# A change to a kernel

A Trainium2 kernel in raw Bass. Each change is traced through the code before it is run; then its result is given, and at the end why.

## The inputs

From the reference program:

~~~python
D_MODEL = 1024
BATCH = 1
SEQ = 1024
DEPTH = 1
DEC_BATCH = 8
DEC_SEQ = 1
PAST_LEN = 1024
PAGE_SIZE = 128
D_MIX = D_MODEL
RET_HEADS = 4
RET_DK = 128
RET_DV = 128
RET_QK_WIDTH = RET_HEADS * RET_DK
RET_WIDTH = RET_HEADS * RET_DV
RET_CHUNK = 128
ROPE_BASE = 10000.0
SWA_Q_HEADS = 8
SWA_KV_HEADS = 2
SWA_HD = 64
SWA_GROUP = SWA_Q_HEADS // SWA_KV_HEADS
SWA_WIDTH = SWA_Q_HEADS * SWA_HD
SWA_KV_WIDTH = SWA_KV_HEADS * SWA_HD
WINDOW = 128
SWA_BLOCK = WINDOW
IN_WIDTHS = (RET_QK_WIDTH, RET_QK_WIDTH, RET_WIDTH, RET_WIDTH, SWA_WIDTH, SWA_KV_WIDTH, SWA_KV_WIDTH)
D_IN = sum(IN_WIDTHS)
IN_SPLITS = tuple(int(v) for v in np.cumsum(IN_WIDTHS)[:-1])
PEER_HEADS = 8
PEER_N_KEYS = 128
PEER_N_EXPERTS = PEER_N_KEYS * PEER_N_KEYS
PEER_D_QUERY = 256
PEER_D_HALF = PEER_D_QUERY // 2
PEER_TOPK = 16
PEER_BLOCK = 128
RMS_EPS = 1e-6
kernel_name = "hymba_retention_swa_sink_peer_step"
_drawn_inputs = setup_inputs
def setup_inputs(seed: int = 0) -> dict:
    key = jax.random.key(seed)
    ks = jax.random.split(key, 15)
    f = jnp.float32
    nrm = lambda k, shp, sc: jax.random.normal(k, shp, f) * sc
    return {
        "x_prompt": nrm(ks[0], (BATCH, SEQ, D_MODEL), 1.0),
        "x_sample": nrm(ks[1], (DEC_BATCH, DEC_SEQ, D_MODEL), 1.0),
        "state_ret": nrm(ks[2], (DEC_BATCH, RET_HEADS, RET_DK, RET_DV), 1.0),
        "cache_swa_k": nrm(ks[3], (DEC_BATCH, WINDOW, SWA_KV_HEADS, SWA_HD), 1.0),
        "cache_swa_v": nrm(ks[4], (DEC_BATCH, WINDOW, SWA_KV_HEADS, SWA_HD), 1.0),
        "norm1_g": 1.0 + nrm(ks[5], (D_MODEL,), 0.02),
        "w_in": nrm(ks[6], (D_MODEL, D_IN), D_MODEL ** -0.5),
        "swa_sinks": nrm(ks[7], (SWA_Q_HEADS,), 0.5),
        "w_out": nrm(ks[8], (D_MIX, D_MODEL), D_MIX ** -0.5),
        "norm2_g": 1.0 + nrm(ks[9], (D_MODEL,), 0.02),
        "peer_w_q": nrm(ks[10], (D_MODEL, PEER_HEADS * PEER_D_QUERY), D_MODEL ** -0.5),
        "peer_sub_keys": nrm(ks[11], (PEER_HEADS, 2, PEER_N_KEYS, PEER_D_HALF), PEER_D_HALF ** -0.5),
        "peer_u": nrm(ks[12], (PEER_N_EXPERTS, D_MODEL), D_MODEL ** -0.5),
        "peer_v": nrm(ks[13], (PEER_N_EXPERTS, D_MODEL), PEER_HEADS ** -0.5),
        "final_g": 1.0 + nrm(ks[14], (D_MODEL,), 0.02),
    }
def setup_inputs(seed=0):
    import zlib
    import numpy as np
    out = dict(_drawn_inputs(seed))
    spreads = {}
    factors = {'swa_sinks': 30.469, 'final_g': 8.122}
    for name, (base, spread) in spreads.items():
        noise = np.random.default_rng([zlib.crc32(name.encode()), seed]).standard_normal(out[name].shape)
        drawn = base * np.exp(spread * noise) if base else spread * noise
        out[name] = __import__('jax').numpy.asarray(drawn.astype(out[name].dtype))
    for name, factor in factors.items():
        out[name] = (out[name] * factor).astype(out[name].dtype)
    return out
~~~

## The kernel

This version passes the check below. Parts that the changes do not touch are left out, as marked.

~~~python
from contextlib import ExitStack
import numpy as np
import concourse.bass as bass
from concourse import mybir
F32 = mybir.dt.float32
U32 = mybir.dt.uint32
ALU = mybir.AluOpType
ACT = mybir.ActivationFunctionType
AX = mybir.AxisListType.X
P = 128
D = 1024
KC = D // P
SEQ = 1024
NB = SEQ // P
NS = 8
NTOK = SEQ + NS
SPAD = 32
RH, HD = 4, 128
QH, KVH, SD = 8, 2, 64
GRP = QH // KVH
D_IN = 4 * RH * HD + QH * SD + 2 * KVH * SD
# ... lines 22 to 24 left out
PH, TK, NK = 8, 16, 128
NHC = 2 * PH
NSC = NHC * NK
SLOTS = PH * TK
HALF = SLOTS // 2
RING = 8
ROWW = 2 * D
HP = P // 2
PAIRS = SLOTS // 2
HPAIRS = PAIRS // 2
EDGE = 4
TICKS = SLOTS
ROUNDS = SLOTS // RING
NCH = 8
CW = D_IN // NCH
BANKS = 4
STG = 4
TILES = NB + 1
LCH = 16
LW = D_IN // LCH
LATE_TILES = [(1,)] * LCH + [(2, 3)] * LCH + [(4, 5, 6, 7, NB)] * LCH
PIECES = [(l, l % LCH, n) for l, tiles in enumerate(LATE_TILES) for n in tiles]
# ... lines 47 to 55 left out
S_SCALE = SD ** -0.5
# ... lines 57 to 61 left out
class Steps:
    def __init__(self, eng, sem):
        self.eng, self.sem, self.n = eng, sem, 0
    def did(self, ins):
        self.n += 1
        ins.then_inc(self.sem, 1)
    def sync(self):
        self.eng.wait_ge(self.sem, self.n)
END = 1 << 30
# ... lines 71 to 80 left out
    gap, at = divmod(q - EARLY, HALFWAY - EARLY)
    chunk, tile = divmod(at, 5)
    return gap * TICKS + GAP_TICKS[chunk * 4 + min(tile, 3)]
def advance(steps, due, now):
    while due <= now:
        due = next(steps, END)
    return due
def hold(eng, sem, count):
    eng.wait_ge(sem, count)
    eng.nop(nofuse=True)
def build(nc, A, out):
    ctx = ExitStack()
    with ctx:
        def sb(name, shape, dt=F32):
            return ctx.enter_context(nc.sbuf_tensor(name, shape, dt))
        def sem(name):
            return ctx.enter_context(nc.semaphore(name))
        ring = sb("ring", [P, RING * ROWW])
        keyw = sb("keyw", [P, KC, NSC])
        wo = sb("wo", [P, KC, D])
        proj = sb("proj", [P, D_IN])
        work = sb("work", [P, 2 * D])
        h = sb("h", [P, D])
        xlo = sb("xlo", [P, D])
        xhi = sb("xhi", [P, D])
        g2b = sb("g2b", [P, D])
        gfb = sb("gfb", [P, D])
# ... lines 108 to 113 left out
        ident = sb("ident", [P, P])
        fold = sb("fold", [P, HP])
# ... lines 116 to 123 left out
        mixTs = sb("mixTs", [P, KC * NS])
        ps = ctx.enter_context(nc.psum_tensor("ps", [P, 8, 512], F32))
        acc = ps[:, 0:2, :].rearrange("p a b -> p (a b)")
# ... lines 127 to 134 stand in the diff
            return ps[:, 2 + a:2 + b, :].rearrange("p a b -> p (a b)")
        row_u = [ring[:, r * ROWW:r * ROWW + D] for r in range(RING)]
        row_v = [ring[:, r * ROWW + D:(r + 1) * ROWW] for r in range(RING)]
        row = [ring[:, r * ROWW:(r + 1) * ROWW] for r in range(RING)]
        x2, xT = work[:, 0:D], work[:, D:2 * D]
        rope = qsT[:, 0:256]
        at = [0]
        def cols(n):
            at[0] += n
            return small[:, at[0] - n:at[0]]
        g1c, qdec, kdec, sinkb, iota16, merge = cols(8), cols(4), cols(4), cols(8), cols(16), cols(NS)
        ssq, rstd, mx, nmx, rs, es, rden = cols(4), cols(4), cols(8), cols(8), cols(8), cols(8), cols(8)
        hs1, hs2, fs1, fs2 = cols(1), cols(1), cols(1), cols(1)
        ssum, srec = cols(8), cols(8)
# ... lines 149 to 155 stand in the diff
                at_[0] += n
                return tensor[:, at_[0] - n:at_[0]]
            return part
        def by_k(part_):
            return part_.rearrange("p (k n) -> p k n", k=KC)
        wof = wo[:].rearrange("p k n -> p (k n)")
        part = space(ring)
        wbuf = [part(KC * CW) for _ in range(2)]
        wqT = [wbuf_[:, i * D:(i + 1) * D] for wbuf_ in wbuf for i in range(2)]
        skT, mask0 = part(NSC), part(2 * P)
# ... lines 166 to 176 stand in the diff
        w_early = [part(KC * LW) for _ in range(3)]
        xT_first = w_early[2][:, 0:D]
        part = space(wof)
        xT_late = part(4 * D + KC * SPAD)
        stg_late = [part(LW) for _ in range(STG)]
        w_late = [part(KC * LW) for _ in range(2)]
        part = space(wof)
        projs, ropes = part(D_IN), part(256)
# ... lines 185 to 192 left out
        def token_rows(n):
            return NS if n == NB else P
# ... lines 195 to 198 left out
        def tokens_T(n, k):
            if n == 0:
                return xT_first[:, k * P:(k + 1) * P]
            if n < 4:
                return xT_early[:, (n - 1) * D + k * P:(n - 1) * D + (k + 1) * P]
            return of_sample(xT_kept, k)[:, 0:NS] if n == NB else of_tile(xT_kept, n - 4, k)
        def late_T(n, k):
            return tokens_T(n, k) if n < 4 else of_tile(xT_late, n - 4, k)
        def late_w(l):
            if l < 2 * LCH:
                return w_early[l % 3], ld_late[l % 3], l // 3 + 1
            return w_late[l % 2], ld_late[l % 2], 2 * LCH // 3 + 1 + (l - 2 * LCH) // 2 + 1
# ... lines 211 to 218 stand in the diff
        ld_wo, ld_wo_first = sem("ld_wo"), sem("ld_wo_first")
# ... lines 220 to 226 stand in the diff
        dve_steps, act_steps = sem("dve_steps"), sem("act_steps")
        ld_proj, ld_res = sem("ld_proj"), sem("ld_res")
        roped, kd_ready = sem("roped"), sem("kd_ready")
# ... lines 230 to 247 left out
        sm = {n: sem("smp_" + n) for n in (
            "kw", "vw", "sel", "qT", "qT_out", "kwT", "kwT_out", "s", "s_out", "sr", "nmax", "exp", "p", "pT",
            "pT_out", "qS", "qS_out", "qSn", "mixr", "mixT", "mixT_out", "vb", "vb_used", "st", "spread", "idx8",
            "rowsx", "roped", "columns", "silu_out", "ov", "st_in", "quarters", "merge_mm", "merged", "own_kv",
            "root_in", "root_out")}
# ... lines 253 to 260 left out
        block = ctx.enter_context(nc.Block())
        def rows_of(vector, n):
            return vector.rearrange("(a n) -> a n", a=1).to_broadcast([P, n])
# ... lines 264 to 273 stand in the diff
                sp.dma_start(wbuf[c % 3].rearrange("p (a f) -> p a f", a=2),
                             A["w_in"][2 * c:2 * c + 2].rearrange("a p f -> p a f")).then_inc(ld_w[c % 3], 16)
            def load_wqT(n):
# ... lines 277 to 280 left out
                sp.dma_start(wqT[n % 4], A["wqT"][n]).then_inc(ld_wq[n % 4], 16)
            def load_late(l):
                if 2 <= l < 2 * LCH:
                    sp.wait_ge(pj_mm, NCH + (LAST_OF[l - 3] + 1 if l > 2 else 0))
                elif l >= 2 * LCH and l % (LCH // 2) >= 2:
                    sp.wait_ge(pj_mm, NCH + LAST_OF[l - 2] + 1)
                buf, landed, _ = late_w(l)
                sp.dma_start(buf, A["w_in"][l % LCH]).then_inc(landed, 16)
            def store_late(q):
                _, c, n = PIECES[q]
                rows_d = quarters_d if n == NB else proj_d[n * P:(n + 1) * P, :]
                sp.wait_ge(pj_out, NCH + q + 1)
                sp.dma_start(rows_d[:, c * LW:(c + 1) * LW], late_stage(q)).then_inc(st_pj[q % STG], 16)
            def late_stored(count):
                for i in range(STG):
                    sp.wait_ge(st_pj[i], 16 * count // STG)
            def late_loads():
# ... lines 298 to 301 left out
                for part_ in range(2):
                    l0 = 2 * LCH + part_ * LCH // 2
                    yield late_tick(FIRST_OF[l0]) - 5
                    sp.wait_ge(o_mm, 2 * part_ + 4)
# ... lines 306 to 314 left out
            def sample():
# ... lines 316 to 319 left out
                sp.dma_start(ropes[0:NS, :], A["c_rope"][SEQ:NTOK, :]).then_inc(sm["columns"], 16)
                sp.dma_start(kw, A["cache_swa_k"]).then_inc(sm["kw"], 16)
                yield SAMPLE_AT + 9
                sp.wait_ge(sm["merged"], 3)
                sp.dma_start(proj_d[SEQ:NTOK, C_KS:D_IN], projs[0:NS, C_KS:D_IN]).then_inc(sm["own_kv"], 16)
                sp.dma_start(vw, A["cache_swa_v"]).then_inc(sm["vw"], 16)
# ... lines 326 to 345 left out
                sp.dma_start(st_s, A["state_ret"]).then_inc(sm["st_in"], 16)
                sp.dma_start(sel8[0:NS, :], A["c_sel8"]).then_inc(sm["st_in"], 16)
# ... lines 348 to 354 left out
            def load_columns(b):
                late_stored({1: FIRST_TILE, 2: EARLY, 3: EARLY}.get(b, len(PIECES)))
                sp.dma_start(proj[:], proj_d[b * P:(b + 1) * P, :]).then_inc(ld_proj, 16)
                sp.dma_start(rope, A["c_rope"][b * P:(b + 1) * P, :]).then_inc(ld_proj, 16)
# ... lines 359 to 361 left out
            def load_wo(b):
# ... lines 363 to 368 left out
                elif b == 3:
                    sp.wait_ge(pj_mm, NCH + len(PIECES))
                    late_stored(len(PIECES))
                else:
                    sp.wait_ge(st_state, 16)
                sp.dma_start(wof, A["w_out"]).then_inc(ld_wo, 16)
# ... lines 375 to 389 stand in the diff
                     (mask0, A["c_wmask0"]), (rope, A["c_rope"][0:P, :])]
            loads += [(sinks64[s * QH:(s + 1) * QH, :], A["swa_sinks"].rearrange("(q a) -> q a", a=1))
# ... lines 392 to 419 stand in the diff
                    load_late(l + 3)
                store_late(q)
                if q == 8:
# ... lines 423 to 427 left out
            due = [next(loads_), next(stores_), next(sample_)]
# ... lines 429 to 455 left out
            sp.dma_start(qsT[0:NS, 0:P], A["c_spread"]).then_inc(sm["sel"], 16)
            sp.dma_start(qsT[:, P:2 * P + NS], A["c_pick"]).then_inc(sm["sel"], 16)
            sp.wait_ge(y_ready, NB)
            sp.dma_start(y_p[(NB - 1) * P:NB * P, :], xT).then_inc(st_y, 16)
# ... lines 460 to 464 left out
        def _(pool):
# ... lines 466 to 480 left out
            for hd in range(PH):
                hold(pool, used, NB * SLOTS + hd + 1)
                fetch(hd, idx8[:, hd:hd + 1])
        @block.tensor
# ... lines 485 to 506 stand in the diff
                                          wide[:, k], start=(k == 0), stop=(k == KC - 1))
                mm.then_inc(pj_mm, 1)
            late_done, mixed = [0], [0]
# ... lines 510 to 515 stand in the diff
                    pe.wait_ge(landed, 16 * count)
                if q >= 2:
                    pe.wait_ge(pj_out, NCH + q - 1)
# ... lines 519 to 521 left out
                for k in range(KC):
# ... lines 523 to 526 left out
                    else:
                        mm = nc.tensor.matmul(o, late_T(n, k), w[:, k, :], start=(k == 0), stop=(k == KC - 1))
                mm.then_inc(pj_mm, 1)
                late_done[0] = q + 1
            def late_pieces():
                for q in range(AHEAD, len(PIECES)):
# ... lines 533 to 539 stand in the diff
                    for half in range(2):
                        pe.wait_ge(keyw_out, 2 * n + half + 1)
                        for k in range(4):
                            mm = nc.tensor.matmul(acc[:, (half * 4 + k) * P:(half * 4 + k + 1) * P],
# ... lines 544 to 548 left out
            def sample():
                yield SAMPLE_AT + 4
                pe.wait_ge(sm["quarters"], 16)
                for n in range(6):
                    lo, hi = n * 512, min(D_IN, n * 512 + 512)
                    if n in (2, 4):
                        yield SAMPLE_AT + 4 + n
                        pe.wait_ge(sm["merged"], n // 2)
# ... lines 557 to 587 left out
                T(SA[0:64, 160:288], ss).then_inc(sm["sr"], 1)
                yield SAMPLE_AT + 41
                pe.wait_ge(sm["p"], 1)
                T(SA[:, 288:352], sr[0:64, :], 64).then_inc(sm["pT"], 1)
# ... lines 592 to 752 left out
            def front(b):
                yield from mixing(b)
                yield from picking(b, P, PICK_AT)
# ... lines 756 to 776 left out
            def spread_samples():
                pe.wait_ge(sm["spread"], 1)
                pe.wait_ge(sm["sel"], 32)
                spread = qsT[0:NS, 0:P]
                for n in range(2):
                    nc.tensor.matmul(F[n], spread, x2[0:NS, n * 512:(n + 1) * 512], start=True, stop=True)
# ... lines 783 to 795 stand in the diff
            for tick in range(TICKS):
                due = advance(steps, due, tick)
                key_due = advance(keys, key_due, tick)
# ... lines 799 to 801 left out
            pieces, sample_, steps = late_pieces(), sample(), fronts()
            late_due, sample_due, due = next(pieces), next(sample_), next(steps)
            for b in range(NB):
# ... lines 805 to 807 left out
                for p in range(PAIRS):
                    tick = 2 * p + 1
                    add_pair(b, p)
                    due = advance(steps, due, b * TICKS + tick)
                    late_due = advance(pieces, late_due, b * TICKS + tick)
                    sample_due = advance(sample_, sample_due, b * TICKS + tick)
                    if b == NB - 1 and p == SPREAD_PAIR:
                        due = advance(steps, due, NB * TICKS)
# ... lines 816 to 829 left out
        def _(act):
            me = Steps(act, act_steps)
            def copy(o, i, **kw_):
                return nc.scalar.activation(o, i, ACT.Copy, **kw_)
            roots = Steps(act, root_in)
            sample_roots = Steps(act, sm["root_in"])
            def root(o, of=roots, out_=root_out):
# ... lines 837 to 862 stand in the diff
                        copy(keyw[:, half * 4:half * 4 + 4, n * NK:(n + 1) * NK],
                             acc[:, half * 512:(half + 1) * 512].rearrange("p (k n) -> p k n", k=4)
                             ).then_inc(keyw_out, 1)
                        yield key_tick(2 * n + half + 1)
            def sample():
                for n in range(3):
# ... lines 869 to 875 stand in the diff
                act.wait_ge(sm["kwT"], 1)
                copy(kwT[:, 0:512], SB).then_inc(sm["kwT_out"], 1)
                nc.scalar.activation(projs[0:NS, C_G:C_G + 512], projs[0:NS, C_G:C_G + 512], ACT.Silu
# ... lines 879 to 881 left out
                copy(kwT[:, 512:1024], SB).then_inc(sm["kwT_out"], 1)
# ... lines 883 to 885 left out
                for j in range(KVH):
                    src = (SA[:, 128:160], SB[:, 0:32])[j]
                    ins = copy(sv[:, j], src.rearrange("p (s i) -> p s i", s=NS), scale=S_SCALE)
                ins.then_inc(sm["s_out"], 1)
                yield SAMPLE_AT + 36
                act.wait_ge(sm["nmax"], 1)
                nc.scalar.activation(sr[0:64, :], sr[0:64, :], ACT.Exp, bias=n64[0:64, :],
                                     accum_out=r64[0:64, :])
# ... lines 894 to 897 left out
                copy(pts, SA[:, 288:352]).then_inc(sm["pT_out"], 1)
                yield SAMPLE_AT + 47
                act.wait_ge(sm["ov"], 1)
                copy(mixTs[:, 32:64], SA[:, 352:384]).then_inc(sm["mixT_out"], 1)
                yield SAMPLE_AT + 57
                act.wait_ge(sm["qS"], 1)
                copy(osT, SA[:, 96:128]).then_inc(sm["qS_out"], 1)
# ... lines 905 to 908 left out
                copy(mixTs[:, 0:32], SA[:, 384:416]).then_inc(sm["mixT_out"], 1)
            def mixing(b):
                yield 13
                act.wait_ge(qkT_mm, b + 1)
                copy(xT, FF(0, 2)).then_inc(qkT_out, 1)
# ... lines 914 to 918 left out
                copy(qsT[:], F[2]).then_inc(qsT_out, 1)
                yield 22
                act.wait_ge(ret_mm, b + 1)
                nc.scalar.activation(x2[:, 0:512], proj[:, C_G:C_G + 512], ACT.Silu).then_inc(silu_ready, 1)
                for j in range(KVH):
                    yield 24 + 6 * j
                    act.wait_ge(sw_nmax, b * 2 + (j + 1))
                    for q in range(GRP):
                        of = swp[j][:, q * 256:(q + 1) * 256]
                        me.did(nc.scalar.activation(of, of, ACT.Exp, bias=nmx[:, j * GRP + q:j * GRP + q + 1],
                                                    accum_out=rs[:, j * GRP + q:j * GRP + q + 1]))
# ... lines 930 to 936 left out
                    for n in range(2):
                        ins = copy(swp[j][:, n * 512:(n + 1) * 512], heads_of(j)[n])
                    ins.then_inc(pT_out, 1)
# ... lines 940 to 944 left out
                copy(xT, FF(0, 2)).then_inc(mixT_out, 1)
            def picking(b, rows, at):
# ... lines 947 to 949 left out
                act.wait_ge(x2T_mm, b + 1)
                src, dst = FF(0, 2), xT
                if rows < P:
# ... lines 953 to 958 stand in the diff
                    copy(proj[0:rows, half * D:(half + 1) * D], FF(2 * half, 2 + 2 * half)[0:rows, :]
                         ).then_inc(sc_out, 1)
                for half in range(2):
                    yield at + TOPK_AT + 19 + half * HALF_TICKS
                    act.wait_ge(best_shift, b * 2 + (half + 1))
                    part_ = gates[0:rows, half * HALF:(half + 1) * HALF]
                    nc.scalar.activation(part_, part_, ACT.Exp).then_inc(best_exp, 1)
            def front(b):
                yield from mixing(b)
                yield from picking(b, P, PICK_AT)
# ... lines 969 to 974 left out
            def take_gates(b, half):
                act.wait_ge(moved[half], b * 32 + 32)
                copy(gateg[:, half], stage[:, half, :, 1]).then_inc(gates_taken, 1)
                act.wait_ge(gates_taken, b * 2 + (half + 1))
                act.nop(nofuse=True)
            def gate_diagonals(p):
                for side in range(2):
                    me.did(copy(gdiag[:, p % 2 * 2 + side], fold[:],
                                scale=gateg[:, p // HPAIRS, side, p % HPAIRS:p % HPAIRS + 1]))
            def weigh(b, p):
# ... lines 985 to 988 left out
                for side in range(2):
                    ins = copy(row_u[r + side][:, 0:HP], gdiag[:, p % 2 * 2 + side], scale=gel[:, r + side:r + side + 1])
                ins.then_inc(diags, 1)
# ... lines 992 to 997 left out
                gate_diagonals(0)
            def sum_out(b):
                act.wait_ge(x2_taken, b + 2)
# ... lines 1001 to 1018 stand in the diff
                due = advance(steps, due, tick)
                key_due = advance(keys, key_due, tick)
            for q in range(AHEAD):
                late_out(q)
                due = advance(steps, due, 83 + q * 5 // 2)
            pieces, sample_, steps = late_pieces(), sample(), fronts()
            late_due, sample_due, due = next(pieces), next(sample_), next(steps)
            for b in range(NB):
# ... lines 1027 to 1029 left out
                for p in range(PAIRS):
                    tick = 2 * p + 1
# ... lines 1032 to 1034 left out
                    due = advance(steps, due, b * TICKS + tick)
                    late_due = advance(pieces, late_due, b * TICKS + tick)
                    sample_due = advance(sample_, sample_due, b * TICKS + tick)
                    if b == NB - 1 and p == SPREAD_PAIR:
                        due = advance(steps, due, NB * TICKS)
# ... lines 1040 to 1042 left out
            copy(xT, acc).then_inc(acc_out, 1)
# ... lines 1044 to 1049 left out
        def _(v):
            me, roots = Steps(v, dve_steps), Steps(v, root_out)
            tt = nc.vector.tensor_tensor
            stt = nc.vector.scalar_tensor_tensor
            ts = nc.vector.tensor_scalar
            def tell(sem_, n=1):
                v.nop(nofuse=True).then_inc(sem_, n)
# ... lines 1057 to 1063 stand in the diff
            tell(used, RING)
            tell(keyw_out, 2)
            sample_roots = Steps(v, sm["root_out"])
            def root_begin(o, i, scale, into=root_in):
                ts(o, i, scale, EPS, ALU.mult, ALU.add).then_inc(into, 1)
            def root_end(o, of=roots):
                of.n += 1
                of.sync()
                me.did(nc.vector.reciprocal(o, o))
                me.sync()
            def root(o, i, scale):
                root_begin(o, i, scale)
# ... lines 1076 to 1089 stand in the diff
                t1 = temp[0:rows, :].rearrange("p (n c h d) -> p n c h d", n=4, c=2, h=RH)
                for n, (half, trig) in enumerate(((0, 0), (1, 1), (0, 1), (1, 0))):
                    for c in range(2):
                        me.did(tt(t1[:, n, c], qk4[:, c, :, :, half],
# ... lines 1094 to 1103 left out
            def gated_norm(rows, pj, o, sq, silu, sums, root_, silu_sem, count, done, at=0, between=(), into=root_in, of=roots):
# ... lines 1105 to 1118 left out
                v.wait_ge(silu_sem, count)
                v.nop(nofuse=True)
                me.sync()
                tt(pj[0:rows, C_MIX:C_MIX + 512], o, silu, ALU.mult).then_inc(done, 1)
            def sample():
# ... lines 1124 to 1126 left out
                v.wait_ge(sm["merged"], 3)
# ... lines 1128 to 1142 left out
                ts(n64[0:64, :], m64[0:64, :], -1.0, None, ALU.mult).then_inc(sm["nmax"], 1)
# ... lines 1144 to 1149 left out
                ts(sp64, sp64, m64[0:64, :], None, ALU.mult).then_inc(sm["p"], 1)
# ... lines 1151 to 1167 left out
                for s in range(NS):
# ... lines 1169 to 1175 left out
                    tell(sm["vb_used"])
                tell(sm["st"])
            def mixing(b, mask):
                first = b == 0
                yield 8
                if first:
                    v.wait_ge(ld_const, 16 * N_CONST)
                else:
                    v.wait_ge(st_y, b * 16)
                    v.nop(nofuse=True)
                    v.wait_ge(ld_proj, b * 32)
                    v.nop(nofuse=True)
                yield from rotate(P, proj, rope, work)
                tell(roped)
                yield 11
                tt(x2[:, 512:1024].rearrange("p (h e) -> p h e", h=RH),
                   proj[:, C_K:C_K + 512].rearrange("p (h e) -> p h e", h=RH),
                   kdec.rearrange("p (h a) -> p h a", a=1).to_broadcast([P, RH, HD]), ALU.mult).then_inc(kd_ready, 1)
                yield 17
                v.wait_ge(st_mm, b + 1)
                tt(x2[:, 0:512], F[0], dmaskT[:].rearrange("p h m -> p (h m)"), ALU.mult).then_inc(stm_ready, 1)
# ... lines 1197 to 1308 left out
            def number(b, half, rows, at):
# ... lines 1310 to 1346 left out
                for side in range(2):
                    tok = slice(side * HP, (side + 1) * HP)
                    for which, to in ((side, stage[tok, half, side]), (1 - side, moving[tok, half])):
                        heads = slice(which * 2, which * 2 + 2)
                        nc.vector.tensor_copy(to[:, 0].bitcast(U32), num[tok, which * HPAIRS:(which + 1) * HPAIRS])
                        ins = tt(to[:, 1].rearrange("p (h k) -> p h k", h=2), g3[tok, heads],
                                 srec[tok, heads].rearrange("p (h a) -> p h a", a=1).to_broadcast([HP, 2, TK]), ALU.mult)
                ins.then_inc(topk_done, 1)
            def picking(b, rows, at):
                hv, xv = h[0:rows, :], x2[0:rows, :]
                yield at + 13
                if b == 0:
                    v.wait_ge(ld_gains, 32)
# ... lines 1360 to 1371 left out
                stt(xv, hv, hs2[0:rows, :], g2b[0:rows, :], ALU.mult, ALU.mult).then_inc(x2_ready, 1)
# ... lines 1373 to 1379 left out
            def front(b, mask):
                yield from mixing(b, mask)
                yield from picking(b, P, PICK_AT)
# ... lines 1383 to 1399 left out
            def expert_dot(b, unit):
                r = unit % RING
                v.wait_ge(ld_row[r], b * (ROUNDS * 16) + (unit // RING * 16 + 16))
                ins = stt(row_u[r], row_u[r], 1.0, (xlo, xhi)[unit % 2][:], ALU.mult, ALU.mult,
                          accum_out=dot[:, r:r + 1])
                if unit % 2:
                    ins.then_inc(dots, 1)
            def block_out_begin(b):
                v.wait_ge(acc_out, b + 1)
                me.did(stt(x2, xT, 1.0, xT, ALU.mult, ALU.mult, accum_out=fs1))
                me.sync()
                root_begin(fs2, fs1, 1.0 / D)
# ... lines 1412 to 1419 stand in the diff
            for b in range(NB):
                take_over(b)
                for unit in range(SLOTS):
# ... lines 1423 to 1427 left out
                    due = advance(steps, due, b * TICKS + unit)
                    sample_due = advance(sample_, sample_due, b * TICKS + unit)
                    if b == NB - 1 and unit == 2 * SPREAD_PAIR:
                        due = advance(steps, due, NB * TICKS)
                        v.wait_ge(topk_done, NB * 2 + 2)
                        nc.vector.tensor_copy(xT[0:NS, 0:P], numbers[0:NS, :]).then_inc(sm["spread"], 1)
                    if b == NB - 1 and unit == 2 * SPREAD_PAIR + 8:
# ... lines 1435 to 1443 left out
                        nc.vector.tensor_copy(idx8[:], proj[:, 256:256 + PH]).then_inc(sm["idx8"], 1)
# ... lines 1445 to 1452 left out
            for p in range(RING // 2):
                for r in (2 * p, 2 * p + 1):
                    v.wait_ge(ld_row[r], NB * ROUNDS * 16 + 16)
                    ins = stt(row_u[r], row_u[r], 1.0, xr, ALU.mult, ALU.mult, accum_out=dot[:, r:r + 1])
                ins.then_inc(dots, 1)
            own = qsT[:, 2 * P:2 * P + NS]
            for p in range(RING // 2):
                v.wait_ge(gelus, p + 1)
                for r in (2 * p, 2 * p + 1):
                    ins = ts(row_u[r][:, 0:NS], own, gel[:, r:r + 1], proj[:, 256 + PH + r:257 + PH + r],
                             ALU.mult, ALU.mult)
                ins.then_inc(diags, 1)
# ... lines 1465 to 1472 left out
            stt(ys, ys, fs2[0:NS, :], gfb[0:NS, :], ALU.mult, ALU.mult).then_inc(y_ready, 1)
# ... lines 1474 to 1479 left out
_INS = ["x_prompt", "x_sample", "state_ret", "cache_swa_k", "cache_swa_v", "norm1_g", "swa_sinks", "w_out",
# ... lines 1481 to 1483 left out
def constants():
# ... lines 1485 to 1497 left out
    out = {
        "c_rope": np.concatenate([cos, sin, cos * K_SCALE, sin * K_SCALE], 1),
        "c_ident": np.eye(P),
        "c_fold": np.tile(np.eye(HP), (2, 1)),
# ... lines 1502 to 1504 left out
        "c_iota": np.tile(np.arange(TK), (P, 1)),
# ... lines 1506 to 1513 left out
def kernel(**inputs):
# ... lines 1515 to 1517 left out
    arrays = {n: np.ascontiguousarray(inputs[n]) for n in _INS}
    w_in = np.asarray(inputs["w_in"])
# ... lines 1520 to 1525 stand in the diff
        np.asarray(inputs["peer_sub_keys"]).transpose(3, 0, 1, 2).reshape(NK, NSC))
    arrays["peer_uv"] = np.concatenate([np.asarray(inputs["peer_u"]), np.asarray(inputs["peer_v"])], axis=1)
    for name in ("cache_swa_k", "cache_swa_v"):
        later = np.roll(np.asarray(inputs[name]), -1, axis=1)
        arrays[name] = np.ascontiguousarray(later.transpose(1, 0, 2, 3).reshape(P, NS, KVH * SD))
# ... lines 1531 to 1541 left out
~~~

## The check

Each version is built for the chip and then run in the instruction-level simulator with its race detector on. The run must end, and the outputs must be finite and agree with the reference within bounds. A version can fail by a data race, a semaphore race, a deadlock, NaN or inf, wrong values, a read of memory that it has not written, or a refusal by the build. The simulator fills memory that was never written with NaN and refuses most reads of bytes that still belong to an earlier tile.

## Change 1, to the kernel above

~~~diff
--- before.py
+++ after.py
@@ -127,8 +127,6 @@
         quarter = [ps[g * SPAD:g * SPAD + NS, 0, 0:256] for g in range(4)]
         F = [ps[:, 2 + i, :] for i in range(6)]
         SA, SB = F[5], F[4]
-        def token_bank(n):
-            return FF(4, 6) if n in (5, 7) else acc
         def heads_of(j):
             return (F[0], F[1]) if j == 0 else (F[2], F[3])
         def FF(a, b):
@@ -149,7 +147,7 @@
         dot, gel = cols(RING), cols(RING)
         qk, sinks64, m64, n64, r64, e64 = cols(4), cols(1), cols(1), cols(1), cols(1), cols(1)
         ssqs, rstds = cols(4), cols(4)
-        tok_sum, tok_root = (hs1, fs1), (hs2, fs2)
+        tok_sum, tok_root = cols(TILES), cols(TILES)
         def space(tensor):
             at_ = [0]
             def part(n):
@@ -166,11 +164,10 @@
         part = space(ring[:, RING // 2 * ROWW:RING * ROWW])
         xT_kept = part(4 * D + KC * SPAD)
         wbuf.append(part(KC * CW))
-        spare = part(D)
         wo_first = by_k(ring[:, RING // 2 * ROWW:RING * ROWW])
-        xa = [xlo[:, :], xhi[:, :], h[:, :], spare, gfb[:, :], g2b[:, :], xlo[:, :], xhi[:, :], h[:, :]]
+        token_places = [h, xlo, xhi, gfb, g2b]
+        place_of, use_of = [0, 1, 2, 3, 4, 1, 2, 1, 2], [1, 1, 1, 1, 1, 2, 2, 3, 3]
         swp = [h, proj]
-        squares = keyw[:, KC - 1, 0:D]
         part = space(wof)
         xT_early = part(3 * D)
         stg_early = [part(LW) for _ in range(STG)]
@@ -211,8 +208,9 @@
         def late_stage(q):
             return (stg_early if q < EARLY else stg_late)[q % STG]
         ld_first, ld_const, ld_skT = sem("ld_first"), sem("ld_const"), sem("ld_skT")
+        ld_g1, ld_xT_first, ld_xT_kept, ld_xT_early = sem("ld_g1"), sem("ld_xT_first"), sem("ld_xT_kept"), sem("ld_xT_early")
         ld_wq = [sem(f"ld_wq{i}") for i in range(4)]
-        ld_x = [sem(f"ld_x{i}") for i in range(6)]
+        ld_x = [sem(f"ld_x{i}") for i in range(5)]
         ld_w = [sem(f"ld_w{i}") for i in range(3)]
         ld_gains = sem("ld_gains")
         ld_late = [sem(f"ld_late{i}") for i in range(3)]
@@ -220,7 +218,7 @@
         st_xT, ld_xT, ret_taken = sem("st_xT"), sem("ld_xT"), sem("ret_taken")
         keyw_mm, keyw_out = sem("keyw_mm"), sem("keyw_out")
         root_in, root_out = sem("root_in"), sem("root_out")
-        xn_ready, xn_T, xn_out = sem("xn_ready"), sem("xn_T"), sem("xn_out")
+        counted, rstd_ready, xT_ready = sem("counted"), sem("rstd_ready"), sem("xT_ready")
         pj_mm, pj_out = sem("pj_mm"), sem("pj_out")
         st_pj = [sem(f"st_pj{i}") for i in range(STG)]
         zeroed = sem("zeroed")
@@ -264,10 +262,10 @@
         @block.sync
         def _(sp):
             def load_x(n):
-                if n >= 6:
-                    sp.wait_ge(xn_T, n - 5)
+                if n >= 5:
+                    sp.wait_ge(counted, {5: 2, 6: 3, 7: 6, 8: 7}[n])
                 src = x_s if n == NB else x_p[n * P:(n + 1) * P, :]
-                sp.dma_start(xa[n][0:token_rows(n), :], src).then_inc(ld_x[n % 6], 16)
+                sp.dma_start(token_places[place_of[n]][0:token_rows(n), :], src).then_inc(ld_x[place_of[n]], 16)
             def load_w(c):
                 if c >= 3:
                     sp.wait_ge(pj_mm, c - 2)
@@ -375,15 +373,14 @@
             def store_y(b):
                 sp.wait_ge(y_ready, b + 1)
                 sp.dma_start(y_p[b * P:(b + 1) * P, :], xT).then_inc(st_y, 16)
+            sp.dma_start(xT_first, A["xT"][0]).then_inc(ld_xT_first, 16)
+            sp.dma_start(g1c, A["norm1_g"].rearrange("(k p) -> p k", p=P), allow_slow_non_contiguous=True).then_inc(ld_g1, 16)
+            load_w(0)
             load_x(0)
-            for dst, src in [(ident[:], A["c_ident"]), (fold[:], A["c_fold"]), (g1c, A["norm1_g"].rearrange("(k p) -> p k", p=P))]:
-                sp.dma_start(dst, src, allow_slow_non_contiguous=True).then_inc(ld_first, 16)
-            load_w(0)
-            load_x(1)
             load_w(1)
-            load_x(2)
+            for dst, src in [(ident[:], A["c_ident"]), (fold[:], A["c_fold"])]:
+                sp.dma_start(dst, src).then_inc(ld_first, 16)
             load_w(2)
-            load_x(3)
             loads = [(qdec, A["c_qdec"]), (kdec, A["c_kdec"]), (iota16, A["c_iota"]), (merge, A["c_merge"]),
                      (sinkb, rows_of(A["swa_sinks"], QH)),
                      (dmaskT[:].rearrange("p h m -> p (h m)"), A["c_dmaskT"]), (wmask[:], A["c_wmask"]),
@@ -392,28 +389,38 @@
                       for s in range(NS)]
             for c in range(3, NCH):
                 load_w(c)
-                load_x(c + 1)
+            sp.dma_start(xT_kept[:, 0:4 * D].rearrange("p (n f) -> p n f", n=4),
+                         A["xT"][4:8].rearrange("n p f -> p n f")).then_inc(ld_xT_kept, 16)
+            sp.dma_start(xT_kept[:, 4 * D:], A["xT_sample"]).then_inc(ld_xT_kept, 16)
             for dst, src in loads:
                 sp.dma_start(dst, src, allow_slow_non_contiguous=True).then_inc(ld_const, 16)
             sp.dma_start(skT, A["sub_keysT"]).then_inc(ld_skT, 16)
             for n in range(4):
                 load_wqT(n)
-            for l in range(3):
-                load_late(l)
-            sp.wait_ge(xn_T, 6)
-            for dst, src in ((g2b, A["norm2_g"]), (gfb, A["final_g"])):
-                sp.dma_start(dst[:], rows_of(src, D)).then_inc(ld_gains, 16)
-            sp.wait_ge(xn_out, TILES)
+            sp.wait_ge(xT_ready, 2)
             sp.dma_start(xT_d, xT_kept).then_inc(st_xT, 16)
-            for n in range(4, 8):
+            for n in range(1, 5):
+                load_x(n)
+            for n in range(4, 6):
                 load_wqT(n)
             sp.wait_ge(st_xT, 16)
             sp.dma_start(wo_first.rearrange("p k n -> p (k n)"), A["w_out"]).then_inc(ld_wo_first, 16)
-            for n in range(8, 12):
+            sp.dma_start(xT_early.rearrange("p (n f) -> p n f", n=3), A["xT"][1:4].rearrange("n p f -> p n f")
+                         ).then_inc(ld_xT_early, 16)
+            for n in range(6, 12):
                 load_wqT(n)
+            for l in range(3):
+                load_late(l)
+            for n in range(5, 7):
+                load_x(n)
+            sp.wait_ge(counted, 5)
+            for dst, src in ((g2b, A["norm2_g"]), (gfb, A["final_g"])):
+                sp.dma_start(dst[:], rows_of(src, D)).then_inc(ld_gains, 16)
             load_residual(0)
             for n in range(12, NHC):
                 load_wqT(n)
+            for n in range(7, TILES):
+                load_x(n)
             for q in range(AHEAD):
                 l = PIECES[q][0]
                 if q == LAST_OF[l] and l + 3 < 2 * LCH:
@@ -485,22 +492,13 @@
         def _(pe):
             def T(o, i, n=P):
                 return nc.tensor.transpose(o, i, ident[0:n, 0:n])
-            pe.wait_ge(ld_first, 48)
             pe.wait_ge(zeroed, 1)
-            def token_transposes(n):
-                rows = token_rows(n)
-                pe.wait_ge(xn_ready, n + 1)
-                if n:
-                    pe.wait_ge(xn_out, n if n < 5 else n - 1)
-                for k in range(KC):
-                    t = T(token_bank(n)[:, k * P:k * P + rows], xa[n][0:rows, k * P:(k + 1) * P], rows)
-                t.then_inc(xn_T, 1)
             def project_first(c):
                 if c >= BANKS:
                     pe.wait_ge(pj_out, c - (BANKS - 1))
                 pe.wait_ge(ld_w[c % 3], 16 * (c // 3 + 1))
                 if c == 0:
-                    pe.wait_ge(xn_out, 1)
+                    pe.wait_ge(xT_ready, 1)
                 wide = wbuf[c % 3].rearrange("p (a k n) -> p k a n", a=2, k=KC)
                 for k in range(KC):
                     mm = nc.tensor.matmul(F[c % BANKS][:, 0:CW].rearrange("p (a n) -> p a n", a=2), tokens_T(0, k),
@@ -510,6 +508,8 @@
             def project_late(q):
                 l, _, n = PIECES[q]
                 buf, landed, count = late_w(l)
+                if q == 0:
+                    pe.wait_ge(xT_ready, 3)
                 if q == FIRST_OF[l]:
                     if q in (EARLY, HALFWAY):
                         pe.wait_ge(ld_xT, 16 if q == EARLY else 32)
@@ -533,7 +533,6 @@
                     yield late_tick(q)
                     project_late(q)
             def key_weights():
-                pe.wait_ge(xn_out, TILES)
                 pe.wait_ge(ld_skT, 16)
                 for n in range(NHC):
                     pe.wait_ge(ld_wq[n % 4], 16 * (n // 4 + 1))
@@ -783,13 +782,9 @@
                 nc.tensor.matmul(F[2][:, 0:P], spread, xT[0:NS, 0:P], start=True, stop=True)
                 nc.tensor.matmul(F[2][:, P:2 * P], spread, gates[0:NS, :], start=True, stop=True
                                  ).then_inc(sm["rowsx"], 1)
-            token_transposes(0)
             for c in range(NCH):
                 project_first(c)
-                if c < 3:
-                    token_transposes(c + 1)
-            for n in range(4, TILES):
-                token_transposes(n)
+            pe.wait_ge(ld_first, 32)
             pe.wait_ge(pj_out, NCH)
             steps, keys = front(0), key_weights()
             due, key_due = next(steps), key_tick(0)
@@ -837,26 +832,25 @@
                 of.n += 1
                 of.sync()
                 nc.scalar.activation(o, o, ACT.Sqrt).then_inc(out_, 1)
-            def tokens_in(n):
-                act.wait_ge(xn_T, n + 1)
-                for k in range(KC):
-                    ins = copy(tokens_T(n, k), token_bank(n)[:, k * P:k * P + token_rows(n)], scale=g1c[:, k:k + 1])
-                ins.then_inc(xn_out, 1)
             def first_out(c):
                 act.wait_ge(pj_mm, c + 1)
-                copy(proj[:, c * CW:(c + 1) * CW], F[c % BANKS][:, 0:CW]).then_inc(pj_out, 1)
+                copy(proj[:, c * CW:(c + 1) * CW], F[c % BANKS][:, 0:CW], scale=tok_root[:, 0:1]).then_inc(pj_out, 1)
             def late_out(q):
                 act.wait_ge(pj_mm, NCH + q + 1)
                 if q >= STG:
                     act.nop(nofuse=True)
                     act.wait_ge(st_pj[q % STG], 16 * (q // STG))
-                copy(late_stage(q), F[4 + q % 2][:, 0:LW]).then_inc(pj_out, 1)
+                if q == 0:
+                    act.nop(nofuse=True)
+                    hold(act, rstd_ready, 2)
+                n = PIECES[q][2]
+                scale = {} if n == NB else {"scale": tok_root[:, n:n + 1]}
+                copy(late_stage(q), F[4 + q % 2][:, 0:LW], **scale).then_inc(pj_out, 1)
             def late_pieces():
                 for q in range(AHEAD, len(PIECES)):
                     yield late_tick(q) + 4
                     late_out(q)
             def key_weights():
-                act.wait_ge(xn_ready, TILES)
                 for n in range(NHC):
                     for half in range(2):
                         act.wait_ge(keyw_mm, 2 * n + half + 1)
@@ -869,7 +863,8 @@
                     yield SAMPLE_AT + 6 + 2 * n
                     act.wait_ge(sm["merge_mm"], n + 1)
                     wide = min(D, D_IN - n * D)
-                    copy(projs[0:NS, n * D:n * D + wide], FF(4, 6)[0:NS, 0:wide]).then_inc(sm["merged"], 1)
+                    copy(projs[0:NS, n * D:n * D + wide], FF(4, 6)[0:NS, 0:wide], scale=tok_root[0:NS, NB:TILES]
+                         ).then_inc(sm["merged"], 1)
                 yield SAMPLE_AT + 17
                 act.wait_ge(sm["qT"], 1)
                 copy(sT, SA[:, 0:96]).then_inc(sm["qT_out"], 1)
@@ -953,6 +948,9 @@
                     src = src.rearrange("p (k t) -> p k t", k=KC)[:, :, 0:rows]
                     dst = dst.rearrange("p (k t) -> p k t", k=KC)[:, :, 0:rows]
                 copy(dst, src).then_inc(x2T_out, 1)
+                if b == 0:
+                    yield at + 25
+                    root(tok_root[:, 1:TILES])
                 for half in range(2):
                     yield at + 31 + half * 8
                     act.wait_ge(sc_mm, b * 4 + (2 * half + 2))
@@ -1001,18 +999,11 @@
                 act.nop(nofuse=True)
                 act.wait_ge(used, b * SLOTS + (SLOTS + RING))
                 copy(xT, acc).then_inc(acc_out, 1)
-            act.wait_ge(ld_first, 48)
-            root(tok_root[0])
-            tokens_in(0)
-            root(tok_root[1])
+            act.wait_ge(ld_first, 32)
+            root(tok_root[:, 0:1])
+            hold(act, rstd_ready, 1)
             for c in range(NCH):
                 first_out(c)
-                if c < 3:
-                    tokens_in(c + 1)
-                if c + 2 < TILES:
-                    root(tok_root[c % 2][0:token_rows(c + 2), :])
-            for n in range(4, TILES):
-                tokens_in(n)
             steps, keys = front(0), key_weights()
             due, key_due = next(steps), key_tick(0)
             for tick in range(88):
@@ -1057,7 +1048,7 @@
             me.did(nc.vector.memset(state[:], 0.0))
             me.did(nc.vector.memset(kTb[:], 0.0))
             me.did(nc.vector.memset(vprev[:], 0.0))
-            me.did(nc.vector.memset(xT_kept[:, 4 * D:4 * D + KC * SPAD], 0.0))
+            me.did(nc.vector.memset(tok_sum, 0.0))
             me.sync()
             tell(zeroed, 1)
             tell(st_y, 16)
@@ -1076,14 +1067,54 @@
                 root_end(o)
             def whole(steps):
                 return advance(steps, 0, TICKS)
-            for n in range(TILES):
-                rows = token_rows(n)
-                xv, total, root_ = xa[n][0:rows, :], tok_sum[n % 2][0:rows, :], tok_root[n % 2][0:rows, :]
-                v.wait_ge(ld_x[n % 6], n // 6 * 16 + 16)
-                me.did(stt(squares[0:rows, :], xv, 1.0, xv, ALU.mult, ALU.mult, accum_out=total))
-                me.sync()
-                root(root_, total, 1.0 / D)
-                ts(xv, xv, root_, None, ALU.mult).then_inc(xn_ready, 1)
+            def gain(tokens_):
+                across = tokens_.shape[1] // KC
+                part_ = by_k(tokens_)
+                me.did(tt(part_, part_, g1c.rearrange("p (k a) -> p k a", a=1).to_broadcast([P, KC, across]), ALU.mult))
+            def count(n):
+                rows, place = token_rows(n), place_of[n]
+                xv = token_places[place][0:rows, :]
+                v.wait_ge(ld_x[place], use_of[n] * 16)
+                me.did(stt(xv, xv, 1.0, xv, ALU.mult, ALU.mult, accum_out=tok_sum[0:rows, n:n + 1]))
+                me.sync()
+                tell(counted)
+            def tokens():
+                yield 11
+                v.wait_ge(ld_xT_kept, 32)
+                for n in range(4):
+                    gain(xT_kept[:, n * D:(n + 1) * D])
+                gain(xT_kept[:, 4 * D:])
+                me.sync()
+                tell(xT_ready)
+                for n in range(1, 5):
+                    yield 40 + n // 4
+                    count(n)
+                yield 42
+                v.wait_ge(ld_xT_early, 16)
+                for n in range(3):
+                    gain(xT_early[:, n * D:(n + 1) * D])
+                me.sync()
+                tell(xT_ready)
+                for n in range(5, 7):
+                    yield 63
+                    count(n)
+                for n in range(7, TILES):
+                    yield 67
+                    count(n)
+                yield 69
+                root_begin(tok_root[:, 1:TILES], tok_sum[:, 1:TILES], 1.0 / D)
+                yield 72
+                root_end(tok_root[:, 1:TILES])
+                tell(rstd_ready)
+            v.wait_ge(ld_g1, 16)
+            v.nop(nofuse=True)
+            v.wait_ge(ld_xT_first, 16)
+            gain(xT_first)
+            me.sync()
+            tell(xT_ready)
+            count(0)
+            root(tok_root[:, 0:1], tok_sum[:, 0:1], 1.0 / D)
+            tell(rstd_ready)
             def rotate(rows, pj, rp, temp):
                 qk4 = pj[0:rows, 0:1024].rearrange("p (c h d t) -> p c h d t", c=2, h=RH, t=2)
                 tab = rp[0:rows, :].rearrange("p (c f d) -> p c f d", c=2, f=2)
@@ -1412,8 +1443,11 @@
             def block_out_end():
                 root_end(fs2)
                 stt(xT, xT, fs2, gfb[:], ALU.mult, ALU.mult).then_inc(y_ready, 1)
-            steps = front(0, mask0)
-            due = next(steps)
+            steps, tokens_ = front(0, mask0), tokens()
+            due, token_due = next(steps), next(tokens_)
+            for tick in range(TICKS):
+                due = advance(steps, due, tick)
+                token_due = advance(tokens_, token_due, tick)
             due = advance(steps, due, TICKS)
             sample_, steps = sample(), fronts()
             sample_due, due = next(sample_), next(steps)
@@ -1520,6 +1554,11 @@
     qs = w_in[:, C_QS:C_KS].reshape(D, KVH, GRP, SD).transpose(0, 2, 1, 3).reshape(D, QH * SD)
     columns = np.concatenate([w_in[:, :C_QS], qs, w_in[:, C_KS:]], axis=1)
     arrays["w_in"] = np.ascontiguousarray(columns.reshape(KC, P, LCH, LW).transpose(2, 1, 0, 3).reshape(LCH, P, KC * LW))
+    arrays["xT"] = np.ascontiguousarray(
+        np.asarray(inputs["x_prompt"]).reshape(NB, P, KC, P).transpose(0, 3, 2, 1).reshape(NB, P, D))
+    arrays["xT_sample"] = np.zeros((P, KC, SPAD), np.float32)
+    arrays["xT_sample"][:, :, 0:NS] = np.asarray(inputs["x_sample"]).reshape(NS, KC, P).transpose(2, 1, 0)
+    arrays["xT_sample"] = arrays["xT_sample"].reshape(P, KC * SPAD)
     arrays["w_out"] = np.ascontiguousarray(np.asarray(inputs["w_out"]).reshape(KC, P, D).transpose(1, 0, 2).reshape(P, KC * D))
     arrays["wqT"] = np.ascontiguousarray(np.asarray(inputs["peer_w_q"]).reshape(D, NHC, NK).transpose(1, 2, 0))
     arrays["sub_keysT"] = np.ascontiguousarray(
~~~

### Trace

1. Hunks in order.
 - `token_bank` goes; PSUM banks 0-1 and 6-7 lose the token transposes.
 - `tok_sum, tok_root` become nine columns each of `small`.
 - `spare`, `xa`, `squares` go; `token_places`, `place_of`, `use_of` arrive.
 - Semaphores: `ld_g1`, `ld_xT_*`, `counted`, `rstd_ready`, `xT_ready` in; `xn_*` out; `ld_x` has 5.
 - `load_x`: new guard and places.
 - Sync queue: transposed tokens loaded from DRAM, order changed.
 - PE: transposes gone; waits on `xT_ready` and `ld_first` 32.
 - ACT: `tok_root` scales on evacuation, one new `root`.
 - DVE: `tok_sum` memset, `gain`, `count`, `tokens`, a tick loop.
 - Host: `xT` and `xT_sample`.

2. Host layout. `reshape(NB, P, KC, P).transpose(0, 3, 2, 1)` takes (tile, token, k, p) to (tile, p, k, token), so column k*128+token on partition p holds x[token, k*128+p]. `tokens_T(0, k)` slices `k * P:(k + 1) * P`, which matches. `xT_sample` is (p, k, 32) with columns 8..31 zero, replacing the removed memset of `xT_kept[:, 4 * D:]`. `g1c` holds g[k*P+p], and `gain` broadcasts it over the last dimension of (p, k, across), with across 128 or 32. The contraction therefore sees x*g, and the missing rstd is per token, hence per output partition: a legal [P, 1] scale on ACT.

3. Is every output scaled once? `first_out` uses column 0. `late_out` uses column n for n = 1..7 and none for n = NB. The sample quarters stay unscaled until the three `merged` copies, columns 0-1023, 1024-2047 and 2048-2815, each with `tok_root[0:NS, NB:TILES]`, shape [8, 1]. Rows 8..127 of that column come from the memset zero, giving 1/sqrt(1e-6) = 1000, finite and unused. Scaling is complete and single on the printed path.

4. Space in `small`: 48 + 48 + 4 + 16 + 16 + 9 + 8 = 149 columns before, 167 after (72 bytes more per partition). The declaration of `small` is left out, so whether 167 fits is undecided here. The ring half: 4352 + 2816 = 7168 of 8192. `wof`: 3072 + 4*176 + 3*1408 = 8000 of 8192. `xT_first` takes 1024 of `w_early[2]`'s 1408.

5. Place reuse. `count(n)` raises `counted` to n+1. Tile 5 goes into `xlo` after `counted` 2, meaning tile 1 done; tile 6 into `xhi` after 3; tile 7 into `xlo` after 6; tile 8 into `xhi` after 7. DVE waits `use_of[n] * 16`: tile 1 at 16, tile 5 at 32, tile 7 at 48 on `ld_x[1]`. Each semaphore has only one DMA in flight, so the full multiple of 16 means landed, as the Trainium skill's DMA page requires. The in-place square is finished before `tell(counted)`, because `me.sync()` precedes it.

6. Could gains overwrite live tokens? `sp.wait_ge(counted, 5)` means tiles 0..4 counted, which includes `gfb` (3) and `g2b` (4). `picking` waits `ld_gains` 32 before reading them. Closed.

7. Order of `xT_kept` against `wo_first`. The sync queue waits `xT_ready` 2 (DVE multiplied and synced), stores, waits `st_xT` 16, then loads `wo_first` over the ring half. That half also holds `wbuf[2]`, last read by chunk 5. The old `xn_out` wait covered that. Now the fence must come from `load_wqT(0..5)`, which overwrite `wbuf[0]` and `wbuf[1]`, last read by chunks 6 and 7. The guard lines are left out, but reuse of `wqT[n % 4]` for n = 4 must follow key matmuls, and PE issues those after all eight `project_first`; the Trainium skill says matmuls complete in program order. So it closes if `load_wqT` guards its own buffer.

8. `xT_early` sits in columns 0..3071 of `wof`, away from `xT_first` at 3776 + 2816 = 6592. DVE waits `ld_xT_early` 16, multiplies, and `xT_ready` becomes 3; PE waits 3 at q == 0. `load_late(2)` over `xT_first` waits `pj_mm` NCH. `load_late(0)` and `load_late(1)` touch fresh columns. No overlap remains.

9. Same-engine hazards on DVE. Relaxed order makes a read after write unsafe without a wait. The `tok_sum` memset is followed by `me.sync()`. `root(tok_root[:, 0:1], ...)` follows `count(0)`, which syncs. At tick 69 `root_begin` reads columns 1..8 after `count(8)`'s sync. `root_end` waits for the ACT root, then reciprocal, sync, `rstd_ready`. Each has its wait.

10. Root pairing. `root_in` and `root_out` are counters shared by all roots but that of `sample_roots`, so both engines must meet them in one order. DVE begins the wide root at 69 and ends at 72; ACT performs it at `at + 25` in block 0's picking. The number `PICK_AT` is left out. On DVE picking's own root follows `at + 13`, and on ACT it sits before the x2T copy in program order. If `at + 25` falls between 69 and 72, PICK_AT is about 45, so picking's begin near 58 precedes 69 on DVE and the order agrees. A different PICK_AT is not excluded by printed lines, but the ticks 69 and 72 fit this arrangement.

11. Deadlock on the sync queue? DVE ticks 40 and 41 need `load_x(1..4)`, issued after `xT_ready` 2 from tick 11, with the store not awaited: no loop. Tick 42 needs `xT_early`, after `load_wqT(5)`, which frees on PE key 1. Tick 63 needs `load_x(5)` and `load_x(6)`, after `load_wqT(11)`, freed by key 7. Tick 67 needs `load_x(7)` after `load_wqT(15)`, freed by key 11. ACT waits at `at + 25` for DVE 69, so ACT must evacuate keys through 10 earlier: PE key 11's second half needs `keyw_out` 24, which is 2 told plus 22 copies. The body of `key_tick` is left out; the 32 half-keys share a loop of 88 ticks, and an even spread puts the 22nd near 60. Likely clear, with no great margin.

12. Does ACT reach q == 0 safely? `late_out(0)` comes after its 88-tick loop and holds `rstd_ready` 2; DVE tells it at tick 72 inside its own loop. Sync's `store_late(0)` follows `load_x(8)` in issue, which needs only `counted` 7. No cycle.

13. Lost waits. `ld_first` had three DMAs (48), now two (32); both printed waits are 32. `ident` is awaited on PE before `front(0)`, its first printed use. ACT's key wait on `xn_ready` protected `squares` in `keyw`, which is gone. Key matmuls in `acc` no longer share banks with transposes, and `tell(keyw_out, 2)` still opens both halves.

14. Are `xlo`/`xhi` free until tick 67? Their writers for block 0 lie in omitted lines; `take_over(0)` is called after the whole DVE tick loop, so a writer tied to it comes later. An earlier writer is not visible.

15. No fault is established by printed lines. The riskiest new access is the `wo_first` load over `wbuf[2]`, closed by the `load_wqT(4)` and `load_wqT(5)` calls ahead of it on the queue. Open points are the width of `small`, the key ticks against 67, and the root order. The forecast is that the version passes.

Verdict before the run: it passes the check (chance of passing: 73 in 100).

### Result

The version failed with a data race.

~~~text
RaceCondition: Single-core race (core 0)
READ(proj) without proper synchronization with prior op WRITE(proj) which is Activation instruction #3, but this READ is only synchronized with Activation instructions through #2.
Prior Instruction I-11541 : ACT Activation wait:S[pj_mm]>=2 out=[dt.float32@proj_set+352:[[2816, 128], [1, 352]]] in=[dt.float32@ps_set+1536:[[4096, 128], [1, 352]], 0, dt.float32@small_set+158:[[168, 128], [1, 1]], 0] func=ActivationFunctionType.Copy  update:S[pj_out]++1
Current Instruction I-16261 : DVE TensorTensor wait:S[ld_const]>=272 out=[dt.float32@work_set:[[2048, 128], [1, 256]]] in=[dt.float32@proj_set:[[2816, 128], [2, 256]], dt.float32@qsT_set:[[512, 128], [0, 4], [1, 64]]] op=AluOpType.mult  update:S[dve_steps]++1
~~~

## Trying a fix

No step of the trace found this. The message sets ACT's copy of chunk 1 into `proj` at 352 (`pj_mm` >= 2) against DVE's read of `proj` columns 0 to 511 in `rotate`. The read waits only for `ld_const` >= 272. `load_w(7)`, ahead of those loads, waits for `pj_mm` 5. Matmul group 4 waited for `pj_out` 1, so only chunk 0's copy is ordered: ACT instruction 2, after the first `Sqrt`. The removed token loop made DVE wait for roots that ACT ran after its `first_out` calls, up to `first_out(6)`. The new DVE path waits for the first root alone. DVE needs `pj_out` NCH before `mixing(0)` touches `proj`; its first-block branch covers `rotate` and every later `proj` access there.

~~~diff
--- before.py
+++ after.py
@@ -1211,4 +1211,6 @@
                 yield 8
                 if first:
+                    v.wait_ge(pj_out, NCH)
+                    v.nop(nofuse=True)
                     v.wait_ge(ld_const, 16 * N_CONST)
                 else:
~~~

Eight `first_out` copies raise `pj_out` to 8, so all of `proj` is written before `rotate` reads it. Later increments come from ACT after those eight. No cycle appears: the copies need `xT_ready` 1 and `rstd_ready` 1, both told before tick 8. The wait also puts all first projections before `xT_ready` 2, hence before `wo_first` lands over `wbuf[2]`. Root order and residual guards in left-out lines remain the risk. Chance of passing: 77 in 100.

The patched version passed the check.

The run confirms the missing DVE wait; the patched version was not run on a chip. The patch cures the race but adds more order than needed: `rotate` reads columns below 1024, chunks 0 to 2, so `pj_out` 3 would do for it. Waiting for all eight also orders `rotate` after the copies of chunks 3 to 7, whose columns it does not read. With 3 alone, the order of the `wo_first` load after chunk 5's matmuls would rest on the guard of `load_wqT`, which is left out. The cause's "columns 0 to 511" should read 0 to 510: 256 elements at step 2.

## Why change 1 failed

A reader on another engine needs a semaphore that covers each write it reads, and CW = 2816/8 = 352 puts columns 0-1023 in chunks 0, 1 and 2. Before the change, tile 8's `root_out` gave DVE that cover. On a chip nothing orders the pair either: by the Trainium skill's architecture page engines run independently and meet only through semaphores, so stale columns are possible, though the later constant loads may often hide it (not run).

The trace in hindsight. Step 13, "Lost waits", is where the trace went wrong by omission. It recounted `ld_first`, ACT's `xn_ready` wait and the `acc` banks, but never asked what DVE's removed `root(root_, total, 1.0 / D)` calls ordered besides the roots. Steps 9 and 10 treated the roots only as a same-engine matter and as pairing.

Listing DVE's first read of `proj` against ACT's eight writes would have shown that PE waits `pj_out` NCH but DVE waits only `ld_const`.

Step 4 left the width of `small` undecided. The message prints a row of 168 and `tok_root` at offset 158 = 149 + 9, so 167 columns fit. Step 15's "No fault is established by printed lines" is false: the lines of `mixing`, `rotate`, `first_out` and the deleted ACT roots that make this race are all printed. Its other open points, the key ticks and the root order, stopped nothing in the patched version's run.

To carry over. When a handshake between two engines is removed, list what the other engine had read and written before each signal, and check that every later conflicting access on the waiting engine is still ordered after it, by one semaphore or by a chain of them.
